# A change to a kernel

A Trainium2 kernel in raw Bass. Each change is traced through the code before it is run; then its result is given, and at the end why.

## The inputs

From the reference program:

~~~python
D_MODEL = 1024
BATCH = 1
SEQ = 512
DEPTH = 2
GRID_W = 64
CTX_LEN = 256
EPS = 1e-6
N_MOD = 6
HY_WIDTH = 512
HY_ORDER = 2
HY_BANDS = 16
HY_EMB = 1 + 2 * HY_BANDS
HY_FFN = 64
SHORT_K = 3
HY_FAST_DECAY = 0.3
HY_SLOW_DECAY = 1.5
HY_TARGET = 1e-2
MLA_HEADS = 8
QK_NOPE = 64
QK_ROPE = 32
V_DIM = 64
Q_LORA = 384
KV_LORA = 256
ROPE_PAIRS = QK_ROPE // 4
ROPE_BASE = 10000.0
ATTN_SCALE = (QK_NOPE + QK_ROPE) ** -0.5
Q_BLOCK = 128
N_GROUPS = 8
EXP_PER_GROUP = 8
N_EXPERTS = N_GROUPS * EXP_PER_GROUP
TOP_K = 2
D_EXPERT = 256
MOE_BLOCK = 128
HY_COLS = (HY_ORDER + 1) * HY_WIDTH
MLA_END = HY_COLS + Q_LORA + KV_LORA + QK_ROPE
IN_COLS = MLA_END + 2 * D_MODEL
kernel_name = "hyena_mla_hier_moe_dit_trunk"
~~~

The reference program's inputs, by name, type and shape:

~~~text
x: float32 [1, 512, 1024]
c: float32 [1, 1024]
ctx: float32 [1, 256, 1024]
c_ctx: float32 [1024]
w_ada: float32 [2, 1024, 6144]
b_ada: float32 [2, 6144]
norm1_g: float32 [2, 1024]
w_in: float32 [2, 1024, 4256]
q_norm_g: float32 [2, 384]
kv_norm_g: float32 [2, 256]
w_uq: float32 [2, 384, 768]
w_ukv: float32 [2, 256, 1024]
sc_w: float32 [2, 3, 1536]
sc_b: float32 [2, 1536]
flt_w1: float32 [2, 33, 64]
flt_b1: float32 [2, 64]
flt_freq: float32 [2, 64]
flt_w2: float32 [2, 64, 64]
flt_b2: float32 [2, 64]
flt_w3: float32 [2, 64, 2048]
flt_bias: float32 [2, 2, 512]
w_hy_o: float32 [2, 512, 1024]
w_mla_o: float32 [2, 512, 1024]
w_out: float32 [2, 1024, 1024]
norm2_g: float32 [2, 1024]
w_router_g: float32 [2, 1024, 8]
b_router_g: float32 [2, 8]
w_router_e: float32 [2, 1024, 64]
b_router_e: float32 [2, 64]
w_gate_e: float32 [2, 64, 1024, 256]
w_up_e: float32 [2, 64, 1024, 256]
w_down_e: float32 [2, 64, 256, 1024]
final_g: float32 [1024]
~~~

## The kernel

This version passes the check below. Parts that the changes do not touch are left out, as marked.

~~~python
import math
from contextlib import ExitStack, contextmanager
import concourse.bass as bass
from concourse import mybir
import numpy as np
F32 = mybir.dt.float32
I32 = mybir.dt.int32
ACT = mybir.ActivationFunctionType
ALU = mybir.AluOpType
AX = mybir.AxisListType
P = 128
D = 1024
KC = D // P
SEQ, CTX = 512, 256
TOK = SEQ + CTX
XT, CT = SEQ // P, CTX // P
# ... lines 17 to 20 left out
GRID_W = 64
HW = 512
HC = HW // P
# ... lines 24 to 29 left out
QC, KVC = QL // P, KVL // P
# ... lines 31 to 43 left out
R_G1, R_G2, R_ADA, R_QG, R_KVG, R_SCW, R_SCB = 0, 8, 16, 64, 67, 69, 105
R_FB = 117
R_ALL = 125
RG_C, RG_CC, RG_ALL = 0, 8, 16
def layout_constants():
# ... lines 49 to 52 left out
    for name, n in (("x", SEQ), ("c", CTX)):
        half = np.arange(n // 2)
# ... lines 55 to 66 left out
    r, col = np.meshgrid(np.arange(rows), np.arange(GRID_W), indexing="ij")
# ... lines 68 to 88 left out
def stage(nc, name, signals, buffers=()):
    with ExitStack() as ctx:
        mine = {n: ctx.enter_context(nc.sbuf_tensor(f"{name}_{n}", shape, dt[0] if dt else F32))
                for n, shape, *dt in buffers}
        sems = {n: nc.alloc_semaphore(f"{name}_{n}") for n in signals}
        with nc.Block() as block:
            yield block, {**mine, **sems}
        nc.clear_and_free_semaphores(list(sems.values()))
        nc.all_engine_barrier()
class Chain:
    def __init__(self, eng, sem, start=0):
        self.eng, self.sem, self.n = eng, sem, start
# ... lines 101 to 116 left out
ADA_RING, ADA_COLS = 4, 512
def of_layer(l):
    return slice(l * FFN, (l + 1) * FFN)
def ada_load(sp, a, w, loaded, g):
    l, blk = divmod(g, N_MOD * D // ADA_COLS)
    src = a["w_ada"].rearrange("l (c p) n -> l p c n", p=P)[l, :, :, blk * ADA_COLS:(blk + 1) * ADA_COLS]
    sp.dma_start(w[:, g % ADA_RING], src).then_inc(loaded[g % ADA_RING], 16)
def prepare_stage(nc, m, a, consts, dram, rows_l, rows_g):
# ... lines 125 to 129 left out
    NI = len(items)
    NF = 2 * HC
    first_ada = [RING]
    for _, _, t, _ in items:
# ... lines 134 to 136 left out
    tiles = [n // P for n in lengths]
    turned = [2 * sum(tiles[:k]) for k in range(NI + 1)]
# ... lines 139 to 157 left out
    with stage(nc, "prep", sems, bufs) as (block, s):
        loaded, h_out = [s[f"ada{k}_in"] for k in range(RING)], [s["h0_out"], s["h1_out"]]
        taps_of, f, out, ss, rn = s["g"], s["f"], s["out"], s["ss"], s["rn"]
        angle, turns = (out[:, i].rearrange("p a b n -> p (a b n)")[:, 0:TOK] for i in range(2))
        def bank(n):
# ... lines 163 to 167 left out
        def _(sp):
# ... lines 169 to 190 left out
            for t in range(TT):
                src = a["x"][0, t * P:(t + 1) * P] if t < XT else a["ctx"][0, (t - XT) * P:(t - XT + 1) * P]
                sp.dma_start(m.resid[:, t], src).then_inc(m.tokens_in, 16)
        @block.tensor
        def _(pe):
# ... lines 196 to 219 left out
            def taps(k):
# ... lines 221 to 312 left out
        def _(act):
# ... lines 314 to 324 left out
            def backward(k):
                act.wait_ge(s["inverse_done"], k + 1)
                for q in range(HC):
                    b = taps_of[:, k % 2, 1, q, 0:lengths[k]]
                    nc.scalar.mul(b, b, rn[:, k % 2, HC + q:HC + q + 1]).then_inc(s["t_done"], 1)
            def turned_out(k):
                if k:
                    act.wait_ge(s["sin_done"], first_unit[k])
                    act.wait_ge(s["cos_done"], first_unit[k])
                for g in range(0, 2 * tiles[k], 2):
                    part, j = divmod(g, tiles[k])
                    act.wait_ge(s["tr_done"], turned[k] + g + 1)
                    nc.scalar.activation(f[:, part, j], m.ps[:, bank(place["turn", k, g])], ACT.Copy).then_inc(s["tr_evac_a"], 1)
            def other(k, j, part):
# ... lines 339 to 343 left out
                nc.scalar.activation(s["other"][:, part], m.ps[:, 6 + part], ACT.Copy).then_inc(s["other_done"], 1)
            def evacuate(g):
# ... lines 346 to 348 left out
                nc.scalar.activation(s["rows"][:, g % 2], m.ps[:, g % 2], ACT.Copy).then_inc(s["rows_evac"], 1)
            for at, n, src in rows_g:
                act.dma_start(s["table"][at:at + n, DEPTH], src).then_inc(s["c_in"], 16)
            act.dma_start(m.ident[:], consts["ident"]).then_inc(s["c_in"], 16)
            for at, n, src in rows_l:
                act.dma_start(s["table"][at:at + n, 0:DEPTH], src).then_inc(s["rows_in"], 16)
# ... lines 355 to 401 left out
        def _(pool):
            for unit, (k, j) in enumerate(units):
                i, l, t, o = items[k]
                pool.wait_ge(s["cos_folded"], unit + 1)
                pool.wait_ge(s["sin_folded"], unit + 1)
                pool.dma_start(dram["h"][l][t][o, :, :, j], out[:, unit % 2]).then_inc(h_out[unit % 2], 16)
            for r in range(2):
                pool.wait_ge(h_out[r], 16 * (len(units) // 2))
        @block.vector
        def _(dve):
            link = Chain(dve, s["dve"])
            def decayed(k):
                i, l, t, o = items[k]
                if k >= 2:
                    dve.wait_ge(s["tr_done"], turned[k - 1])
# ... lines 417 to 421 left out
                    nc.vector.tensor_tensor(taps_of[:, k % 2, e, q, 0:lengths[k]], m.ps[:, bank(place["taps", k, g]), 0:lengths[k]],
                                            s[f"decay{t}"][:, q], ALU.mult).then_inc(s["f_done"], 1)
# ... lines 424 to 431 left out
            def combine(k):
                g, n = taps_of[:, k % 2], lengths[k]
                for q in range(HC):
                    dve.wait_ge(s["t_done"], HC * k + q + 1)
                    last = nc.vector.scalar_tensor_tensor(g[:, 0, q, 0:n], g[:, 0, q, 0:n], rn[:, k % 2, q:q + 1], g[:, 1, q, 0:n], ALU.mult, ALU.add)
                last.then_inc(s["combined"], 1)
            def split(k):
                i, l, t, o = items[k]
                g, n, col = taps_of[:, k % 2], lengths[k], R_FB + o * HC
# ... lines 441 to 443 left out
            def turned_out(k):
                if k:
                    dve.wait_ge(s["sin_done"], first_unit[k])
                    dve.wait_ge(s["cos_done"], first_unit[k])
                for g in range(1, 2 * tiles[k], 2):
                    part, j = divmod(g, tiles[k])
                    dve.wait_ge(s["tr_done"], turned[k] + g + 1)
                    nc.vector.tensor_copy(f[:, part, j], m.ps[:, bank(place["turn", k, g])]).then_inc(s["tr_evac_v"], 1)
            def fold(k, j, part):
# ... lines 453 to 459 left out
                nc.vector.tensor_tensor(out[:, unit % 2, 1, part], m.ps[:, 4 + part], s["other"][:, part],
                                        ALU.subtract).then_inc(s[folded], 1)
# ... lines 462 to 532 left out
def first_norm_stage(nc, m, dram, prefetch):
    streams = spans(True)
    work = [(t, at // P + j) for t, at, n in streams for j in range(n // P)]
    NT = len(work)
    sems = ["sq_done", "chain", "root_done", "diag_done", "tr_done", "evac_a", "evac_v", "mod_turned", "mod_kept"]
# ... lines 538 to 540 left out
    with stage(nc, "norm1", sems, bufs) as (block, s):
        @block.sync
        def _(sp):
            sp.wait_ge(s["mod_kept"], 1)
            for l in range(DEPTH):
                sp.dma_start(dram["mod"][l].rearrange("t m (c p) -> (t m c) p", p=P), s["mod"][:, l]).then_inc(m.mod_rows, 16)
            sp.dma_start(dram["gain"].rearrange("l t k (c p) -> (l t k c) p", p=P), s["mod"][0:4 * DEPTH * KC, 2]).then_inc(m.mod_rows, 16)
            prefetch(sp)
        @block.scalar
        def _(act):
# ... lines 551 to 559 left out
            def keep(t, at, n, past):
                for c in range(0, KC, 2):
                    act.wait_ge(s["tr_done"], past)
                    nc.scalar.activation(m.u[:, c, at:at + n], m.ps[:, c, 0:n], ACT.Identity, scale=m.gain[:, 0, t, 0, c:c + 1],
                                         bias=m.mod[:, 0, t, c:c + 1]).then_inc(s["evac_a"], 1)
            act.wait_ge(s["mod_turned"], 1)
            for k, n in ((0, 2 * N_MOD * KC), (1, 2 * N_MOD * KC), (2, 4 * DEPTH * KC)):
                last = nc.scalar.activation(s["mod"][0:n, k], m.ps[0:n, 7, k * P:(k + 1) * P], ACT.Copy)
# ... lines 568 to 576 left out
        def _(pe):
            for l in range(DEPTH):
                nc.tensor.transpose(m.ps[0:2 * N_MOD * KC, 7, l * P:(l + 1) * P], m.mod[:, l].rearrange("p t n -> p (t n)"), m.ident[:])
            nc.tensor.transpose(m.ps[0:4 * DEPTH * KC, 7, 2 * P:3 * P], m.gain.rearrange("p l t k c -> p (l t k c)"),
                                m.ident[:]).then_inc(s["mod_turned"], 1)
            pe.wait_ge(s["mod_kept"], 1)
            for j, (t, tile) in enumerate(work):
                at = streams[t][1] // P
                pe.wait_ge(s["diag_done"], j + 1)
                if t and tile == at:
                    pe.wait_ge(s["evac_a"], KC // 2)
                    pe.wait_ge(s["evac_v"], KC // 2)
                for c in range(KC):
                    last = nc.tensor.matmul(m.ps[:, c, (tile - at) * P:(tile - at + 1) * P], m.resid[:, tile, c * P:(c + 1) * P], s["diag"][:, j % 2],
                                            start=True, stop=True)
                last.then_inc(s["tr_done"], 1)
        @block.vector
        def _(dve):
            link = Chain(dve, s["chain"])
            def scale(j):
# ... lines 597 to 601 left out
                if j >= 2:
                    dve.wait_ge(s["tr_done"], j - 1)
                nc.vector.tensor_scalar_mul(s["diag"][:, j % 2], m.ident[:], r).then_inc(s["diag_done"], 1)
            def keep(t, at, n, past):
                for c in range(1, KC, 2):
                    dve.wait_ge(s["tr_done"], past)
                    nc.vector.tensor_scalar(m.u[:, c, at:at + n], m.ps[:, c, 0:n], m.gain[:, 0, t, 0, c:c + 1], m.mod[:, 0, t, c:c + 1],
                                            ALU.mult, ALU.add).then_inc(s["evac_v"], 1)
            for j in range(2, NT + 2):
                scale(j - 2)
                if j - 1 in ended:
                    keep(*ended[j - 1], j - 1)
BLEND_SIGNALS = ["g_in", *(f"y{j}_in" for j in range(TT)), "weights_spread", "sum_done", "gain_done", "added", "sq_done", "chain", "root_done", "scaled",
                 "tr_done", "evac_a", "evac_v", "out_done", "out_stored"]
ACT_CHUNKS = 4
def blend(nc, m, l, a, dram, s, homes, streams, out):
    work = [(t, at // P + j) for t, at, n in streams for j in range(n // P)]
    NT = len(work)
# ... lines 620 to 629 left out
        for t, _, _ in streams:
# ... lines 631 to 633 left out
    def sync(sp):
        sp.wait_ge(s["late_done"], 1)
        for j, (t, tile) in enumerate(work):
# ... lines 637 to 644 left out
    def gpsimd(pool):
        for j, (t, tile) in enumerate(work):
            for k in range(2):
                nc.gpsimd.tensor_scalar(spread[:, j, k], m.ident[:], m.weight[:, k, tile:tile + 1], None, ALU.mult).then_inc(s["weights_spread"], 1)
    def tensor(pe):
        def sums(j):
# ... lines 651 to 654 left out
            for half in range(2):
                for k in range(2):
                    last = nc.tensor.matmul(m.ps[:, 2 * (j % 2) + half], spread[:, j, k], y[j][:, k, half * 512:(half + 1) * 512],
                                            start=k == 0, stop=k == 1)
            last.then_inc(s["sum_done"], 1)
        def turn(j):
# ... lines 661 to 666 left out
            last.then_inc(s["tr_done"], 1)
# ... lines 668 to 672 left out
    def scalar(act):
# ... lines 674 to 681 left out
        def scale(j):
            act.wait_ge(s["chain"], 5 * j + 5)
            if j >= 2:
                act.wait_ge(s["tr_done"], j - 1)
            nc.scalar.mul(scaled[:, j % 2], m.resid[:, work[j][1]], r[:, j:j + 1]).then_inc(s["scaled"], 1)
        def keep(j):
            t, tile = work[j]
            act.wait_ge(s["tr_done"], j + 1)
            for c in range(ACT_CHUNKS):
                last = nc.scalar.activation(homes["u"][:, c, tile * P:(tile + 1) * P], m.ps[:, 4 + 2 * (j % 2) + c // 4, (c % 4) * P:(c % 4 + 1) * P],
                                            ACT.Identity, scale=m.gain[:, l + 1, t, 0, c:c + 1], bias=m.mod[:, l + 1, t, c:c + 1])
            last.then_inc(s["evac_a"], 1)
        nc.scalar.activation(tmp[:, 0:1], m.ones[:, 0:1], ACT.Sqrt)
        for j in range(NT + 2):
            if 1 <= j <= NT:
                root(j - 1)
                if not final:
                    scale(j - 1)
# ... lines 700 to 703 left out
    def vector(dve):
# ... lines 705 to 721 left out
        def keep(j):
            t, tile = work[j]
            dve.wait_ge(s["tr_done"], j + 1)
# ... lines 725 to 729 left out
            nc.vector.scalar_tensor_tensor(homes["o"][:, j], m.resid[:, work[j][1]], r[:, j:j + 1], homes["fg"][:], ALU.mult, ALU.mult).then_inc(s["out_done"], 1)
        dve.wait_ge(s["g_in"], 16 * (len(streams) + final))
        for j in range(NT + 2):
            if 1 <= j <= NT:
                variance(j - 1)
            if j < NT:
                gate(j)
            if 1 <= j <= NT:
                refine(j - 1)
            if j < NT:
                add(j)
            if 1 <= j <= NT and final:
                output(j - 1)
            if j >= 2 and not final:
                keep(j - 2)
    lanes.early_loads, lanes.sync, lanes.gpsimd, lanes.tensor, lanes.scalar, lanes.vector = early_loads, sync, gpsimd, tensor, scalar, vector
    return lanes
def hyena_in_loads(w_in, l, early, g):
    w, loaded = early
    def run(sp):
        sp.dma_start(w[:, g % 2], w_in[l].rearrange("(c p) n -> p c n", p=P)[:, :, g * HW:(g + 1) * HW]).then_inc(loaded[g % 2], 16)
    return run
def hyena_in_stage(nc, m, l, w_in, streams, early, then):
# ... lines 753 to 773 stand in the diff
                    pe.wait_ge(s["tr_evac"], 2 * i)
                for t, at, n in streams:
                    by_parity = s["conv"][:, i % 2, at:at + n].rearrange("p (x r q) -> p q x r", r=P, q=2)
                    for j in range(n // P):
# ... lines 778 to 842 stand in the diff
def conv_load(sp, early, name, l, o, consts, dram):
    buf, loaded = early[name]
    kind, t = name[:-1], int(name[-1])
    src = dram["h"][l][t][o] if kind == "h" else consts[f"{kind}_{'xc'[t]}"].rearrange("e (j p) k -> p e j k", p=P)
    sp.dma_start(buf[:], src).then_inc(loaded, 16)
def latent_units(l):
    kv, q = range(QC, QC + KVC), range(QC)
    x, c = spans(True)
    if l < DEPTH - 1:
        units = [(i, *part) for i in (*kv, *q) for part in (x, c)]
        upon_forward = {0: [0], 1: [1], 2: [2], 3: [3], 4: [4], 5: [5], 6: [6], 7: [7]}
        upon_inverse = {6: [8], 7: [9]}
    else:
        units = [(i, *part) for i in kv for part in (x, c)] + [(i, *x) for i in q]
        upon_forward = {0: [0], 1: [1], 2: [3], 3: [5]}
        upon_inverse = {0: [2], 1: [4], 2: [6]}
    return units, upon_forward, upon_inverse
def latent_loads(sp, l, w_in, latent, k):
    w, loaded = latent["w"], latent["in"]
    cols = slice(QL, QL + KVL) if k else slice(0, QL)
    sp.dma_start(w[:, :, cols], w_in[l].rearrange("(c p) n -> p c n", p=P)[:, :, Q0:KR0][:, :, cols]).then_inc(loaded[k], 16)
def conv_stage(nc, m, l, streams, consts, dram, early, w_in, latent):
    HALF = HW // 2
    jobs = [(t, at, n, o, half) for o in range(2) for t, at, n in streams for half in range(2)]
    NJ = len(jobs)
    order0 = {(t, half): i for i, (t, _, _, o, half) in enumerate(jobs) if o == 0}
# ... lines 869 to 876 left out
    with stage(nc, f"conv{l}", sems, bufs) as (block, s):
        data = {**early, **{name: (s[name], s[f"{name}_in"]) for name in own}}
        @block.sync
        def _(sp):
            latent_loads(sp, l, w_in, latent, 1)
            for name in own:
                conv_load(sp, data, name, l, 0, consts, dram)
            latent_loads(sp, l, w_in, latent, 0)
            for t, _, _ in streams:
                sp.wait_ge(s["dve"], 2 * order0[t, 1] + 1)
                conv_load(sp, data, f"h{t}", l, 1, consts, dram)
        @block.tensor
        def _(pe):
            def forward(i):
                t, at, n, o, half = jobs[i]
                J, tok0, cols = n // P // 2, at // P, slice(half * HALF, (half + 1) * HALF)
                src = m.x1 if o else m.v
                dft, loaded = data[f"dft{t}"]
                pe.wait_ge(loaded, 16)
                if o:
                    pe.wait_ge(s["evac"], order0[t, half] + 1)
                if i >= 1:
                    pe.wait_ge(s["z_done"], i)
                for j in range(J):
                    for e in range(4):
                        for x in range(J):
                            last = nc.tensor.matmul(m.ps[:, 2 * j + e // 2, (e % 2) * HALF:(e % 2 + 1) * HALF],
                                                    dft[:, e, x, j * P:(j + 1) * P],
                                                    src[:, tok0 + PARITY[e] * J + x, cols], start=x == 0, stop=x == J - 1)
                last.then_inc(s["fwd_done"], 1)
            def inverse(i):
                t, at, n, o, half = jobs[i]
# ... lines 909 to 915 left out
                for q in range(2 * J if o == 0 else 2):
                    for parity in (range(2) if o else (q // J,)):
                        parts = ((0, 0), (1, 3)) if parity == 0 else ((0, 2), (1, 1))
                        k = 0
                        for part, e in parts:
                            for x in range(J):
                                if o == 0:
                                    out, lhs, rhs = (m.ps[:, b + q // 2, (q % 2) * HALF:(q % 2 + 1) * HALF],
                                                     mat[:, e, x, (q % J) * P:(q % J + 1) * P], y[:, parity, x, part])
                                else:
                                    out, lhs, rhs = (m.ps[:, b + q, parity * n // 2:(parity + 1) * n // 2],
                                                     y[:, parity, x, part, q * P:(q + 1) * P], mat[:, e, x])
                                last = nc.tensor.matmul(out, lhs, rhs, start=k == 0, stop=k == 2 * J - 1)
# ... lines 929 to 949 left out
        def _(act):
            def raws(of):
                for n in of:
                    i, t, at, size = units[n]
                    raw = latent["kv"][:, i - QC] if i >= QC else latent["q"][:, i]
                    act.wait_ge(s["latent_done"], n + 1)
                    nc.scalar.activation(raw[:, at:at + size], m.ps[:, 6 + n % 2, 0:size], ACT.Copy).then_inc(s["raw_done"], 1)
            for i, (t, at, n, o, half) in enumerate(jobs):
                J = n // P // 2
                act.wait_ge(s["fwd_done"], i + 1)
                if i >= 1:
                    act.wait_ge(s["z_done"], i)
                nc.scalar.activation(s["other"][:, 0:J], m.ps[:, 1:2 * J:2], ACT.Copy).then_inc(s["other_done"], 1)
                raws(upon_forward.get(i, ()))
                if i >= 1:
                    raws(upon_inverse.get(i - 1, ()))
            raws(upon_inverse.get(NJ - 1, ()))
        @block.gpsimd
        def _(pool):
            for i, (t, at, n, o, half) in enumerate(jobs):
                J = n // P // 2
                pool.wait_ge(s["u_done"], i + 1)
                u = s["u"][:, :, 0:J]
                nc.gpsimd.tensor_tensor(u[:, :, :, 0], u[:, :, :, 0], u[:, :, :, 1], ALU.add).then_inc(s["sine_done"], 1)
        @block.vector
        def _(dve):
            link = Chain(dve, s["dve"])
            def products(i):
                t, at, n, o, half = jobs[i]
                J = n // P // 2
# ... lines 980 to 982 left out
                h = transfer[:, :, :, :, half * HALF:(half + 1) * HALF]
# ... lines 984 to 987 left out
                first, other = m.ps[:, 0:2 * J:2], s["other"][:, 0:J]
                nc.vector.tensor_tensor(z[:, 0].rearrange("p j c n -> p j (c n)"), first, other, ALU.add)
                nc.vector.tensor_tensor(z[:, 1].rearrange("p j c n -> p j (c n)"), first, other, ALU.subtract).then_inc(s["z_done"], 1)
# ... lines 991 to 997 left out
            def sums(i):
                t, at, n, o, half = jobs[i]
                J = n // P // 2
                w, u, y = s["t"][:, :, 0:J], s["u"][:, :, 0:J], s["y"][:, i % 2, :, 0:J]
                link(nc.vector.tensor_tensor(w[:, :, :, 0], w[:, :, :, 0], w[:, :, :, 1], ALU.subtract))
                nc.vector.tensor_tensor(y[:, 0, :, 0], w[:, 0, :, 0], w[:, 1, :, 0], ALU.add)
                nc.vector.tensor_tensor(y[:, 1, :, 0], w[:, 0, :, 0], w[:, 1, :, 0], ALU.subtract)
                dve.wait_ge(s["sine_done"], i + 1)
                nc.vector.tensor_tensor(y[:, 0, :, 1], u[:, 0, :, 0], u[:, 1, :, 0], ALU.subtract)
                nc.vector.tensor_tensor(y[:, 1, :, 1], u[:, 0, :, 0], u[:, 1, :, 0], ALU.add).then_inc(s["y_done"], 1)
                dve.wait_ge(s["y_done"], i + 1)
            def gate(i):
                t, at, n, o, half = jobs[i]
                dve.wait_ge(s["inv_done"], i + 1)
                b = 4
                if o == 0:
                    x = m.x1[:, at // P:(at + n) // P, half * HALF:(half + 1) * HALF]
                    got = m.ps[:, b:b + n // P // 2].rearrange("p b (q c) -> p (b q) c", q=2)
                    nc.vector.tensor_tensor(x, got, x, ALU.mult).then_inc(s["evac"], 1)
                else:
                    for c in range(2):
                        out, x = (z[:, 2 * half + c, at:at + n].rearrange("p (x q) -> p q x", q=2) for z in (m.yh, m.x2))
# ... lines 1020 to 1027 left out
def qkv_stage(nc, m, l, w_in, w_ukv, consts, streams_q, latent, values, then):
# ... lines 1029 to 1032 left out
    src = w_in[l].rearrange("(c p) n -> p c n", p=P)
    wv, wv_in = values
    with stage(nc, f"qkv{l}", ["wkr_in", "rope_in", "zeroed", "swapped", "mm_done", "sq_done",
# ... lines 1036 to 1045 left out
        def _(sp):
            sp.wait_ge(s["zeroed"], 1)
            sp.dma_start(s["wkr"][:, :, NOPE:QK], src[:, :, KR0:G0]).then_inc(s["wkr_in"], 16)
            sp.dma_start(m.rope[:], consts["rope"]).then_inc(s["rope_in"], 16)
            for c in range(KVC):
                v_cols = w_ukv[l, c * P:(c + 1) * P].rearrange("p (h k) -> p h k", h=HEADS)[:, :, NOPE:NOPE + VD]
                sp.dma_start(wv[:, c], v_cols).then_inc(wv_in, 16)
            then(sp)
        @block.gpsimd
        def _(pool):
            nc.gpsimd.memset(s["wkr"][:], 0.0).then_inc(s["zeroed"], 1)
            pool.wait_ge(s["zeroed"], 1)
            nc.gpsimd.memset(m.key[NOPE:QK, :, 0:SEQ], 0.0).then_inc(s["key_zeroed"], 1)
            pool.wait_ge(s["key_zeroed"], 1)
            pool.wait_ge(s["wkr_in"], 16)
            raw = s["wkr"][:, :, NOPE:QK].rearrange("p c (a h k) -> p c a h k", a=2, h=2)
            swap = s["wkr"][:, :, QK:P].rearrange("p c (a h k) -> p c a h k", a=2, h=2)
            for h in range(2):
                for a in range(2):
                    nc.gpsimd.tensor_copy(swap[:, :, a, h], raw[:, :, a, 1 - h]).then_inc(s["swapped"], 1)
        @block.tensor
        def _(pe):
            def sums(k):
                first, past = ((0, QC), (QC, QC + KVC))[k]
# ... lines 1070 to 1082 left out
            def rotary(t, at, size):
# ... lines 1084 to 1086 left out
                last.then_inc(s["mm_done"], 1)
# ... lines 1088 to 1095 left out
        def _(act):
            nc.scalar.mul(s["g"][:], m.cols[:, l, R_QG:R_QG + QC], SCALE)
            def root(turn, k):
                act.wait_ge(s["dve"], 5 * turn + 1)
                part = slice(k * NQ, k * NQ + tiles_of[k])
                nc.scalar.activation(s["r"][:, part], s["var"][:, part], ACT.Sqrt).then_inc(s["root_done"], 1)
            for i in order:
                n = sum(n for _, _, n in streams(i))
                nc.scalar.activation(s["sq"][:, i, 0:n], raw_of(i)[:, 0:n], ACT.Square).then_inc(s["sq_done"], 1)
            root(0, 1)
            root(1, 0)
        @block.vector
        def _(dve):
# ... lines 1109 to 1129 left out
            dve.wait_ge(s["mm_done"], 1)
# ... lines 1131 to 1135 left out
            dve.wait_ge(s["mm_done"], 2)
# ... lines 1137 to 1139 left out
def attention_loads(eng, l, i, a, early):
    wq, wk, loaded = early
    wq_src = a["w_uq"][l].rearrange("(c p) (h k) -> p c h k", p=P, k=QK)
    wk_src = a["w_ukv"][l].rearrange("(c p) (h k) -> p c h k", p=P, k=NOPE + VD)
    def run(h):
        eng.dma_start(wq[:, h, :, 0:QK], wq_src[:, :, i * 2 + h]).then_inc(loaded[h], 16)
        eng.dma_start(wk[:, h], wk_src[:, :, i * 2 + h, 0:NOPE]).then_inc(loaded[h], 16)
    return run
def attention_stage(nc, m, l, a, streams_q, early, values_w, then):
# ... lines 1149 to 1154 left out
        for at, k0, nk in ((0, 0, TOK), (GQ, 0, TOK)) + (((SEQ, SEQ, CTX),) if ctx_q else ()):
# ... lines 1156 to 1168 left out
    wq, wk, loaded = early
    wv, wv_in = values_w
    first = (("v", 0), ("v", 1), ("p", 0), ("v", 2), ("p", 1), ("v", 3), ("p", 2), ("v", 4), ("p", 3), ("v", 5)) + ((("p", 4),) if ctx_q else ())
    with stage(nc, f"attn{l}", ["swapped", "key_copied", "v_done", "v_evac", "proj_done", "rot_done", "proj_act", "rotated",
# ... lines 1173 to 1185 left out
        def _(sp):
            for i in range(1, NPAIR):
                for h in range(2):
                    sp.wait_ge(s["proj_done"], NK * i)
                    attention_loads(sp, l, i, a, early)(h)
            then(sp)
        @block.gpsimd
        def _(pool):
# ... lines 1194 to 1201 left out
            def rotate(i, h):
                pool.wait_ge(s["rot_done"], 2 * i + h + 1)
                nc.gpsimd.tensor_tensor(s["q"][QK:P, i % 2, h, 0:SEQ], s["t"][QK:P, h, 0], s["t"][QK:P, h, 1], ALU.add).then_inc(s["rotated"], 1)
# ... lines 1205 to 1209 left out
            nc.gpsimd.tensor_copy(s["key"][NOPE:P, :, 0:SEQ], m.key[NOPE:P, :, 0:SEQ]).then_inc(s["key_copied"], 1)
            pool.wait_ge(s["key_copied"], 1)
            nc.gpsimd.tensor_copy(s["key"][NOPE:QK, :, SEQ:TOK], m.key[NOPE:QK, :, SEQ:TOK]).then_inc(s["key_copied"], 1)
# ... lines 1213 to 1266 left out
            def transposes(u):
                nk = units[u][6]
                pe.wait_ge(s["norm_done"], u + 1)
                if u == 0:
                    pe.wait_ge(s["v_evac"], TT)
                if u >= 1:
                    pe.wait_ge(s["ta_done"], u)
                    pe.wait_ge(s["tv_done"], u)
                na = act_share(nk)
                for k in range(nk // P):
                    kb = k if k < na else k - na
                    last = nc.tensor.transpose(m.ps[:, 4 if k < na else 5, kb * P:(kb + 1) * P], s["p"][:, u % 4, k * P:(k + 1) * P], m.ident[:])
                last.then_inc(s["tr_done"], 1)
# ... lines 1280 to 1406 left out
    w, loaded = early
    for at, n, src, col in ((0, KC, a["w_in"], G0), (KC, KC, a["w_in"], G0 + D), (2 * KC, HC, a["w_hy_o"], 0),
                            (2 * KC + HC, HC, a["w_mla_o"], 0)):
        eng.dma_start(w[:, b, at:at + n], src[l].rearrange("(c p) n -> p c n", p=P)[:, :, bass.ds(i * (2 * P) + (b * P + col), P)]
                      ).then_inc(loaded[b], 16)
def merge_stage(nc, m, l, a, streams, early, then):
    n_tok = sum(n for _, _, n in streams)
    H, KH = n_tok // 2, KC // 2
    w, loaded = early
    X, Y, Z, W = range(4)
    u = m.u
    u11, u12, u21, u22 = (u[:, k * KH:(k + 1) * KH, n * H:(n + 1) * H] for k in range(2) for n in range(2))
    with stage(nc, f"merge{l}", ["t1_done", "t2_done", "t3_done", "t4_done", "s1_done", "s2_done", "s3_done", "s4_done",
# ... lines 1420 to 1423 left out
        t1, t2, t3, t4 = u12, s["t2"][:], s["t3"][:], s["t4"][:]
        def blocks(c):
            a11, a12, a21, a22 = (w[:, c % 2, k * KH:(k + 1) * KH] for k in range(4))
            s1, s2, s4 = (s["s"][:, c % 2, k] for k in range(3))
# ... lines 1428 to 1431 left out
        def _(sp):
            for c in range(2, KC):
                sp.wait_ge(s["p4_done"], c - 1)
                sp.wait_ge(s["branches_done"], c - 1)
                merge_loads(sp, l, c // 2, c % 2, a, early)
            then(sp)
        @block.gpsimd
        def _(pool):
            def weight_sums(c):
                a11, a12, a21, a22, s1, s2, s3, s4 = blocks(c)
                pool.wait_ge(loaded[c % 2], 64 * (c // 2 + 1))
                nc.gpsimd.tensor_tensor(s1, a21, a22, ALU.add).then_inc(s["s1_done"], 1)
                pool.wait_ge(s["s1_done"], c + 1)
                nc.gpsimd.tensor_tensor(s2, s1, a11, ALU.subtract).then_inc(s["s2_done"], 1)
                pool.wait_ge(s["s2_done"], c + 1)
                nc.gpsimd.tensor_tensor(s3, a11, a21, ALU.subtract).then_inc(s["s3_done"], 1)
                nc.gpsimd.tensor_tensor(s4, a12, s2, ALU.subtract).then_inc(s["s4_done"], 1)
# ... lines 1449 to 1459 left out
        def _(pe):
            def product(bank, lhs, rhs):
                for k in range(KH):
                    ins = nc.tensor.matmul(m.ps[:, bank, 0:H], lhs[:, k], rhs[:, k], start=k == 0, stop=k == KH - 1)
                return ins
            def gate_products(c):
                a11, a12, a21, a22, s1, s2, s3, s4 = blocks(c)
# ... lines 1467 to 1532 left out
        def _(dve):
            nc.vector.tensor_tensor(t3, u22, u12, ALU.subtract).then_inc(s["t3_done"], 1)
            dve.wait_ge(s["t3_done"], 1)
            nc.vector.tensor_tensor(t1, u12, u11, ALU.subtract).then_inc(s["t1_done"], 1)
            dve.wait_ge(s["t1_done"], 1)
            nc.vector.tensor_tensor(t2, u22, t1, ALU.subtract).then_inc(s["t2_done"], 1)
            dve.wait_ge(s["t2_done"], 1)
            nc.vector.tensor_tensor(t4, u21, t2, ALU.subtract).then_inc(s["t4_done"], 1)
# ... lines 1541 to 1545 left out
            for c in range(KC):
                g, p1, p5 = gates(c), s["p1"][:, c % 2], s["p5"][:, c % 2]
# ... lines 1548 to 1551 left out
                nc.vector.tensor_tensor(g[:, 1], m.ps[:, Y, 0:H], p1, ALU.add).then_inc(s["u2_done"], 1)
# ... lines 1553 to 1555 left out
                nc.vector.tensor_tensor(g[:, 0], m.ps[:, X, 0:H], p1, ALU.add).then_inc(s["c11_done"], 1)
# ... lines 1557 to 1559 left out
                nc.vector.tensor_tensor(p1, m.ps[:, Y, 0:H], g[:, 1], ALU.add).then_inc(s["u3_done"], 1)
                dve.wait_ge(s["u3_done"], c + 1)
                dve.wait_ge(s["p5_kept"], c + 1)
                nc.vector.tensor_tensor(g[:, 1], g[:, 1], p5, ALU.add).then_inc(s["u4_done"], 1)
                nc.vector.tensor_tensor(g[:, 3], p1, p5, ALU.add).then_inc(s["c22_done"], 1)
                dve.wait_ge(s["p3_done"], c + 1)
                dve.wait_ge(s["u4_done"], c + 1)
                nc.vector.tensor_tensor(g[:, 1], m.ps[:, Z, 0:H], g[:, 1], ALU.add).then_inc(s["c12_done"], 1)
                dve.wait_ge(s["p4_done"], c + 1)
                nc.vector.tensor_tensor(g[:, 2], m.ps[:, W, 0:H], p1, ALU.add).then_inc(s["c21_done"], 1)
            products(KC - 1)
def out_loads(eng, l, w_out, early):
    w, loaded = early
# ... lines 1573 to 1576 left out
    NT = len(work)
    R = NG + NE
    w, loaded = early
# ... lines 1580 to 1586 left out
        def _(sp):
            sp.wait_ge(m.mod_rows, 16 * (DEPTH + 1))
            for t, _, _ in streams:
                for k, src in enumerate((mod_row(dram, l, t, 2), gain_row(dram, l, t, 1), mod_row(dram, l, t, 3))):
                    sp.dma_start(s["g"][:, t, k], src).then_inc(s["g_in"], 16)
            then(sp)
            for j, (t, tile) in enumerate(work):
                sp.wait_ge(s["utok_done"], j + 1)
                sp.dma_start(dram["u"][tile * P:(tile + 1) * P], s["utok"][:, j % 2]).then_inc(u_out[j % 2], 16)
            for k in range(2):
                sp.wait_ge(u_out[k], 16 * (NT // 2))
# ... lines 1598 to 1628 left out
        def _(act):
            for j, (t, tile) in enumerate(work):
                act.wait_ge(s["added"], j + 1)
                if j >= 1:
                    act.wait_ge(s["sq_done"], j)
                nc.scalar.activation(s["t"][:], m.resid[:, tile], ACT.Square, accum_out=s["ss"][:, j:j + 1]).then_inc(s["sq_done"], 1)
                act.wait_ge(s["chain"], 5 * j + 1)
                nc.scalar.activation(s["r"][:, j:j + 1], s["var"][:, j:j + 1], ACT.Sqrt).then_inc(s["root_done"], 1)
                act.wait_ge(s["tr_done"], j + 1)
                if j >= 1:
                    act.wait_ge(s["lg_done"], j)
                nc.scalar.activation(s["ut"][:], m.ps[:, 4:6].rearrange("p b (c q) -> p (b c) q", q=P), ACT.Copy).then_inc(s["ut_done"], 1)
# ... lines 1641 to 1669 left out
def chip_memory(nc, ctx):
    def sb(name, shape, dtype=F32):
        return ctx.enter_context(nc.sbuf_tensor(name, shape, dtype))
# ... lines 1673 to 1683 left out
    m.ps = ctx.enter_context(nc.psum_tensor("ps", [P, 8, 512], F32))
    return m
def mixers(nc, m, l, a, consts, dram, late, begun):
    last = l == DEPTH - 1
    streams = spans(not last)
# ... lines 1689 to 1760 left out
    loaded = picks["router_in"]
# ... lines 1762 to 1767 left out
def router_stage(nc, m, l, streams, picks, then):
    n_tok = sum(n for _, _, n in streams)
    NT = n_tok // P
# ... lines 1771 to 1773 left out
    bias, triu, lg = picks["bias"], picks["triu"], picks["lg"]
# ... lines 1775 to 1784 left out
        def _(pe):
            pe.wait_ge(s["hot_done"], 1)
            nc.tensor.matmul(m.ps[:, 6, 0:NT * NE], triu[:], s["both"][:].rearrange("p t e -> p (t e)"), start=True, stop=False)
            nc.tensor.matmul(m.ps[:, 6, 0:NT * NE], m.ones[:], s["before"][:, 0:NT].rearrange("p t e -> p (t e)"), start=False, stop=True)
            last = nc.tensor.matmul(m.ps[:, 7, 0:NE], m.ones[:], s["before"][:, NT], start=True, stop=True)
            last.then_inc(s["rank_done"], 1)
            pe.wait_ge(s["slots_done"], 1)
            for k in range(2):
                for j in range(NT):
                    last = nc.tensor.matmul(m.ps[0:SLOTS, 0, 0:NE], s["slot"][:, k, j], s["tag"][:, k, j],
                                            start=k == 0 and j == 0, stop=k == 1 and j == NT - 1)
            last.then_inc(s["table_done"], 1)
        @block.scalar
        def _(act):
            act.wait_ge(s["exps"], 1)
            nc.scalar.activation(s["e"][:], s["e"][:], ACT.Exp).then_inc(s["exps"], 1)
            act.wait_ge(s["exps"], 3)
            nc.scalar.activation(s["ex"][:], s["ex"][:], ACT.Exp).then_inc(s["exps"], 1)
# ... lines 1803 to 1842 left out
            link(nc.vector.tensor_tensor(s["before"][:, 1], s["before"][:, 0], s["both"][:, 0], ALU.add))
            for j in range(1, NT):
                last = nc.vector.tensor_tensor(s["before"][:, j + 1], s["before"][:, j], s["both"][:, j], ALU.add)
# ... lines 1846 to 1898 left out
        last = nc.tensor.transpose(ps[:, c * SLOTS:(c + 1) * SLOTS], src.rearrange("p (q c) -> p c q", c=n)[:, c], ident[0:SLOTS, 0:SLOTS])
# ... lines 1900 to 1908 left out
def moe_stage(nc, m, l, a, dram, ring, homes, streams, picks, out):
    slots, gu_in, down_in = ring
    wgu, wd = [gate_up_part(w) for w in slots], [down_part(w) for w in slots]
    n_tok = sum(n for _, _, n in streams)
    NT = n_tok // P
# ... lines 1914 to 1933 left out
        def rounds(eng, body, after_first=None):
# ... lines 1935 to 1946 left out
        def _(sp):
            def next_gate_up(j, b):
                wait(sp, s["gu_done"], j - (RU - 1))
                load_gate_up(sp, a, l, j, slots[b], gu_in[b])
            def next_down(j, b):
                wait(sp, s["down_done"], j - (RU - 1))
                load_down(sp, a, l, j, slots[b], down_in[b])
            next_gate_up(RU, 0)
            with sp.Fori(1, NE // RU) as i:
                for b in range(1, RU + 1):
                    next_gate_up(i * RU + b, b % RU)
                    next_down(i * RU + b - 1, b - 1)
            for j in range(NE // RU * RU + 1, NE):
                next_gate_up(j, j % RU)
                next_down(j - 1, (j - 1) % RU)
            next_down(NE - 1, (NE - 1) % RU)
            joined.early_loads(sp)
            late.sync(sp)
            joined.sync(sp)
# ... lines 1966 to 2087 left out
                link(nc.vector.scalar_tensor_tensor(s["at"][:], s["q"][:], -float(SLOTS), pos[:, :, 0:NT], ALU.mult, ALU.add))
# ... lines 2089 to 2216 left out
def experts(nc, m, l, a, consts, dram, late, out_early, out):
    streams = spans(l < DEPTH - 1)
    n_tok = sum(n for _, _, n in streams)
    with ExitStack() as whole:
# ... lines 2221 to 2235 left out
        m.rows = whole.enter_context(nc.sbuf_tensor(f"rows{l}", [P, NE + overflow_blocks(TOK)], I32))
        picks = {name: whole.enter_context(nc.sbuf_tensor(f"pick_{name}{l}", shape, F32))
                 for name, shape in (("sel", [P, 2, TT, NE]), ("pos", [P, 2, TT]), ("cnt", [P, NE]), ("iota", [P, IOTA_COLS]))}
        picks["router_in"] = nc.alloc_semaphore(f"router_in{l}")
        with ExitStack() as until_moe:
            for name, shape in (("wr", [P, KC, NG + NE]), ("bias", [P, NG + NE]), ("triu", [P, P]), ("lg", [P, n_tok // P, NG + NE])):
                picks[name] = until_moe.enter_context(nc.sbuf_tensor(f"pick_{name}{l}", shape, F32))
# ... lines 2243 to 2254 left out
def trunk(nc, a, consts, out):
    with ExitStack() as ctx:
        m = chip_memory(nc, ctx)
        dram = {"u": nc.dram_tensor("rows_in", [TOK, D], F32).ap(), "y": nc.dram_tensor("rows_out", [A_ALL, D], F32).ap(),
                "mod": nc.dram_tensor("mod_rows", [DEPTH, 2, N_MOD, D], F32).ap(), "gain": nc.dram_tensor("gain_rows", [DEPTH, 2, 2, D], F32).ap(),
# ... lines 2260 to 2270 left out
def kernel(**inputs):
# ... lines 2272 to 2278 left out
    for name, value in layout_constants().items():
        arrays[f"const_{name}"] = value
        consts[name] = nc.dram_tensor(f"const_{name}", value.shape, F32, kind="ExternalInput").ap()
# ... lines 2282 to 2285 left out
~~~

## The check

Each version is built for the chip and then run in the instruction-level simulator with its race detector on. The run must end, and the outputs must be finite and agree with the reference within bounds. A version can fail by a data race, a semaphore race, a deadlock, NaN or inf, wrong values, a read of memory that it has not written, or a refusal by the build. The simulator fills memory that was never written with NaN and refuses most reads of bytes that still belong to an earlier tile.

## Change 1, to the kernel above

~~~diff
--- before.py
+++ after.py
@@ -753,21 +753,54 @@
     n_tok = sum(n for _, _, n in streams)
     tiles = n_tok // P
     NT = 3 * HC
-    PAD = TOK + 4
-    first = {0: 1, 1: SEQ + 3}
+    NP = NT // 2
+    H, KH = n_tok // 2, KC // 2
+    B1, B6, B5, B4, B2, B3 = 0, 1, 2, 3, 6, 7
     w, loaded = early
-    with stage(nc, f"hyin{l}", ["mm_done", "p_done", "mid_done", "conv_done", "zeroed", "taps",
+    u11, u12, u21, u22 = (m.u[:, k * KH:(k + 1) * KH, n * H:(n + 1) * H] for k in range(2) for n in range(2))
+    with stage(nc, f"hyin{l}", ["t1_done", "t2_done", "t3_done", "t4_done", "s1_done", "s2_done", "s3_done", "s4_done",
+                                "p1_done", "p2_done", "p3_done", "p4_done", "p5_done", "p6_done", "p7_done", "p1_kept",
+                                "c11_done", "u2_done", "u4_done", "c12_done", "u3_done", "c22_done", "c21_done", "mid_done", "conv_done", "taps",
                                 "tr_done", "tr_evac"],
-               [("p", [P, 2, PAD]), ("conv", [P, 2, TOK])]) as (block, s):
+               [("t", [P, 4, KH, H]), ("s", [P, 3, KH, P]), ("p1", [P, H]), ("c", [P, 2, 2, n_tok]), ("conv", [P, 2, TOK])]) as (block, s):
+        t1, t2, t3, t4 = (s["t"][:, k] for k in range(4))
+        s1, s2, s4 = (s["s"][:, k] for k in range(3))
         def col(row, i):
             return m.cols[:, l, row + i:row + i + 1]
+        def weights(i):
+            g, at = i // 2, (i % 2) * 2 * P
+            return (w[:, g % 2, k * KH:(k + 1) * KH, at + half * P:at + (half + 1) * P] for half in range(2) for k in range(2))
+        def weights_in(eng, i):
+            g = i // 2
+            eng.wait_ge(loaded[g % 2], 16 * (g // 2 + 1))
+        def before(eng, name, n):
+            if n > 0:
+                eng.wait_ge(s[name], n)
         @block.sync
         def _(sp):
-            sp.wait_ge(s["mm_done"], HC)
+            sp.wait_ge(s["p4_done"], 2)
             hyena_in_loads(w_in, l, early, 2)(sp)
             then(sp)
+        @block.gpsimd
+        def _(pool):
+            for i in range(NP):
+                a11, a12, a21, a22 = weights(i)
+                weights_in(pool, i)
+                before(pool, "p5_done", i)
+                nc.gpsimd.tensor_tensor(s1, a21, a22, ALU.add).then_inc(s["s1_done"], 1)
+                pool.wait_ge(s["s1_done"], i + 1)
+                before(pool, "p6_done", i)
+                nc.gpsimd.tensor_tensor(s2, s1, a11, ALU.subtract).then_inc(s["s2_done"], 1)
+                pool.wait_ge(s["s2_done"], i + 1)
+                before(pool, "p3_done", i)
+                nc.gpsimd.tensor_tensor(s4, a12, s2, ALU.subtract).then_inc(s["s4_done"], 1)
+                nc.gpsimd.tensor_tensor(a21, a11, a21, ALU.subtract).then_inc(s["s3_done"], 1)
         @block.tensor
         def _(pe):
+            def product(bank, lhs, rhs):
+                for k in range(KH):
+                    ins = nc.tensor.matmul(m.ps[:, bank, 0:H], lhs[:, k], rhs[:, k], start=k == 0, stop=k == KH - 1)
+                return ins
             def transposes(i):
                 pe.wait_ge(s["conv_done"], i + 1)
                 if i >= 1:
@@ -778,65 +811,116 @@
                         parity, x = divmod(j, n // P // 2)
                         last = nc.tensor.transpose(m.ps[:, 4 + t, j * P:(j + 1) * P], by_parity[:, parity, x], m.ident[:])
                 last.then_inc(s["tr_done"], 1)
-            for i in range(NT):
-                if i % HC == 0:
-                    g = i // HC
-                    pe.wait_ge(loaded[g % 2], 16 * (g // 2 + 1))
-                if i >= 2:
-                    pe.wait_ge(s["p_done"], i - 1)
-                    pe.wait_ge(s["mid_done"], i - 1)
-                for t, at, n in streams:
-                    for c in range(KC):
-                        last = nc.tensor.matmul(m.ps[:, 2 * (i % 2) + t, 0:n], w[:, (i // HC) % 2, c, (i % HC) * P:(i % HC + 1) * P],
-                                                m.u[:, c, at:at + n], start=c == 0, stop=c == KC - 1)
-                last.then_inc(s["mm_done"], 1)
-                if 1 <= i <= 2 * HC:
-                    transposes(i - 1)
+            for i in range(NP):
+                a11, a12, s3, a22 = weights(i)
+                turned = 1 <= i <= HC
+                weights_in(pe, i)
+                before(pe, "u3_done", i)
+                product(B1, a11, u11).then_inc(s["p1_done"], 1)
+                before(pe, "c11_done", i)
+                product(B2, a12, u21).then_inc(s["p2_done"], 1)
+                pe.wait_ge(s["s4_done"], i + 1)
+                before(pe, "c12_done", i)
+                product(B3, s4, u22).then_inc(s["p3_done"], 1)
+                pe.wait_ge(s["s2_done"], i + 1)
+                pe.wait_ge(s["t2_done"], 1)
+                before(pe, "u2_done", i)
+                product(B6, s2, t2).then_inc(s["p6_done"], 1)
+                if turned:
+                    transposes(2 * i - 2)
+                pe.wait_ge(s["s1_done"], i + 1)
+                pe.wait_ge(s["t1_done"], 1)
+                before(pe, "u4_done", i)
+                before(pe, "c22_done", i)
+                product(B5, s1, t1).then_inc(s["p5_done"], 1)
+                pe.wait_ge(s["s3_done"], i + 1)
+                pe.wait_ge(s["t3_done"], 1)
+                pe.wait_ge(s["p1_kept"], i + 1)
+                product(B1, s3, t3).then_inc(s["p7_done"], 1)
+                pe.wait_ge(s["t4_done"], 1)
+                before(pe, "c21_done", i)
+                product(B4, a22, t4).then_inc(s["p4_done"], 1)
+                if turned:
+                    transposes(2 * i - 1)
         @block.scalar
         def _(act):
-            act.wait_ge(s["zeroed"], 1)
-            for i in range(NT):
-                if 2 <= i <= 2 * HC + 1:
-                    k = i - 2
-                    act.wait_ge(s["tr_done"], k + 1)
-                    dst = m.v if k < HC else m.x1
-                    for half in range(2):
-                        a, b = 4 * half, min(4 * half + 4, tiles)
-                        if a < b:
-                            ins = nc.scalar.activation(dst[:, a:b, (k % HC) * P:(k % HC + 1) * P],
-                                                       m.ps[:, 4 + half, 0:(b - a) * P].rearrange("p (j c) -> p j c", c=P),
-                                                       ACT.Copy)
-                            ins.then_inc(s["tr_evac"], 1 if tiles > 4 else 2)
-                act.wait_ge(s["mm_done"], i + 1)
-                if i >= 2:
-                    act.wait_ge(s["conv_done"], i - 1)
-                for t, at, n in streams:
-                    last = nc.scalar.activation(s["p"][:, i % 2, first[t]:first[t] + n], m.ps[:, 2 * (i % 2) + t, 0:n], ACT.Copy)
-                last.then_inc(s["p_done"], 1)
-                dst = s["conv"][:, i % 2] if i < 2 * HC else m.x2[:, i - 2 * HC]
-                if 2 <= i < 2 * HC:
-                    act.wait_ge(s["tr_done"], i - 1)
-                for t, at, n in streams:
-                    last = nc.scalar.activation(dst[:, at:at + n], m.ps[:, 2 * (i % 2) + t, 0:n], ACT.Identity,
-                                                scale=col(R_SCW + NT, i), bias=col(R_SCB, i))
-                last.then_inc(s["mid_done"], 1)
+            def turned_out(k):
+                act.wait_ge(s["tr_done"], k + 1)
+                dst = m.v if k < HC else m.x1
+                for half in range(2):
+                    a, b = 4 * half, min(4 * half + 4, tiles)
+                    if a < b:
+                        ins = nc.scalar.activation(dst[:, a:b, (k % HC) * P:(k % HC + 1) * P],
+                                                   m.ps[:, 4 + half, 0:(b - a) * P].rearrange("p (j c) -> p j c", c=P),
+                                                   ACT.Copy)
+                        ins.then_inc(s["tr_evac"], 1 if tiles > 4 else 2)
+            def middle(k):
+                dst = s["conv"][:, k % 2] if k < 2 * HC else m.x2[:, k - 2 * HC]
+                if 2 <= k < 2 * HC:
+                    act.wait_ge(s["tr_done"], k - 1)
+                nc.scalar.activation(dst[:, 0:n_tok], s["c"][:, (k // 2) % 2, k % 2], ACT.Identity,
+                                     scale=col(R_SCW + NT, k), bias=col(R_SCB, k)).then_inc(s["mid_done"], 1)
+            for i in range(NP):
+                act.wait_ge(s["p1_done"], i + 1)
+                before(act, "c21_done", i)
+                nc.scalar.activation(s["p1"][:], m.ps[:, B1, 0:H], ACT.Copy).then_inc(s["p1_kept"], 1)
+                if i >= 1:
+                    act.wait_ge(s["c22_done"], i)
+                    middle(2 * i - 1)
+                if 1 <= i <= HC:
+                    turned_out(2 * i - 2)
+                act.wait_ge(s["c12_done"], i + 1)
+                middle(2 * i)
+                if 1 <= i <= HC:
+                    turned_out(2 * i - 1)
+            middle(NT - 1)
         @block.vector
         def _(dve):
-            nc.vector.memset(s["p"][:], 0.0).then_inc(s["zeroed"], 1)
-            for i in range(NT):
-                dst = s["conv"][:, i % 2] if i < 2 * HC else m.x2[:, i - 2 * HC]
-                dve.wait_ge(s["mid_done"], i + 1)
-                dve.wait_ge(s["p_done"], i + 1)
-                for k, tap in enumerate((0, 2)):
+            nc.vector.tensor_tensor(t3, u22, u12, ALU.subtract).then_inc(s["t3_done"], 1)
+            nc.vector.tensor_tensor(t1, u12, u11, ALU.subtract).then_inc(s["t1_done"], 1)
+            dve.wait_ge(s["t1_done"], 1)
+            nc.vector.tensor_tensor(t2, u22, t1, ALU.subtract).then_inc(s["t2_done"], 1)
+            dve.wait_ge(s["t2_done"], 1)
+            nc.vector.tensor_tensor(t4, u21, t2, ALU.subtract).then_inc(s["t4_done"], 1)
+            p1 = s["p1"][:]
+            def short_conv(k):
+                src, dst = s["c"][:, (k // 2) % 2, k % 2], s["conv"][:, k % 2] if k < 2 * HC else m.x2[:, k - 2 * HC]
+                dve.wait_ge(s["mid_done"], k + 1)
+                for tap in (0, 2):
                     for t, at, n in streams:
-                        f = first[t] + tap - 1
-                        last = nc.vector.scalar_tensor_tensor(dst[:, at:at + n], s["p"][:, i % 2, f:f + n],
-                                                              col(R_SCW + tap * NT, i), dst[:, at:at + n],
-                                                              ALU.mult, ALU.add)
-                    if k == 0:
+                        out, shifted = (at + 1, at) if tap == 0 else (at, at + 1)
+                        last = nc.vector.scalar_tensor_tensor(dst[:, out:out + n - 1], src[:, shifted:shifted + n - 1],
+                                                              col(R_SCW + tap * NT, k), dst[:, out:out + n - 1], ALU.mult, ALU.add)
+                    if tap == 0:
                         last.then_inc(s["taps"], 1)
-                        dve.wait_ge(s["taps"], i + 1)
+                        dve.wait_ge(s["taps"], k + 1)
                 last.then_inc(s["conv_done"], 1)
+            for i in range(NP):
+                c = s["c"][:, i % 2]
+                c11, c12, c21, c22 = c[:, 0, 0:H], c[:, 0, H:2 * H], c[:, 1, 0:H], c[:, 1, H:2 * H]
+                if i >= 2:
+                    dve.wait_ge(s["mid_done"], 2 * i - 2)
+                dve.wait_ge(s["p1_kept"], i + 1)
+                dve.wait_ge(s["p2_done"], i + 1)
+                nc.vector.tensor_tensor(c11, m.ps[:, B2, 0:H], p1, ALU.add).then_inc(s["c11_done"], 1)
+                if i >= 1:
+                    short_conv(2 * i - 1)
+                dve.wait_ge(s["p6_done"], i + 1)
+                nc.vector.tensor_tensor(c21, m.ps[:, B6, 0:H], p1, ALU.add).then_inc(s["u2_done"], 1)
+                dve.wait_ge(s["p5_done"], i + 1)
+                dve.wait_ge(s["u2_done"], i + 1)
+                nc.vector.tensor_tensor(c12, m.ps[:, B5, 0:H], c21, ALU.add).then_inc(s["u4_done"], 1)
+                dve.wait_ge(s["p3_done"], i + 1)
+                dve.wait_ge(s["u4_done"], i + 1)
+                nc.vector.tensor_tensor(c12, m.ps[:, B3, 0:H], c12, ALU.add).then_inc(s["c12_done"], 1)
+                dve.wait_ge(s["p7_done"], i + 1)
+                nc.vector.tensor_tensor(p1, m.ps[:, B1, 0:H], c21, ALU.add).then_inc(s["u3_done"], 1)
+                dve.wait_ge(s["u3_done"], i + 1)
+                nc.vector.tensor_tensor(c22, m.ps[:, B5, 0:H], p1, ALU.add).then_inc(s["c22_done"], 1)
+                dve.wait_ge(s["p4_done"], i + 1)
+                nc.vector.tensor_tensor(c21, m.ps[:, B4, 0:H], p1, ALU.add).then_inc(s["c21_done"], 1)
+                short_conv(2 * i)
+            short_conv(NT - 1)
 def conv_shape(name):
     n = (SEQ, CTX)[int(name[-1])]
     return [P, 2, n // P // 2, 2, HW] if name[0] == "h" else [P, 4, n // P // 2, n // 2]
~~~

### Trace

1. Hunks in order.
 - Setup: `PAD` and `first` go. `NP`, `H`, `KH` and banks `B1, B6, B5, B4, B2, B3 = 0, 1, 2, 3, 6, 7` arrive. Buffer `p` is replaced by `t`, `s`, `p1` and `c`; `conv` stays. Many semaphores are new.
 - Helpers `weights`, `weights_in`, `before`; sync now waits `p4_done` 2.
 - A new gpsimd block forms s1, s2, s4 and overwrites a21 with s3.
 - Tensor: 12 direct products become 6 trips of seven products, with transposes between them.
 - Scalar: copies P1 to `p1`, then runs `middle` and `turned_out` on the new schedule.
 - Vector: t1 to t4, seven combinations per trip, and `short_conv` reading `c` instead of padded `p`.

2. Algebra. `weights` yields a11, a12, a21, a22 with half as the output row and k as the inner half; at i=3, g=1 and at=256, so the columns are tiles 6 and 7, equal to 2i and 2i+1. T4 is u21 − t2, so C21 = U3 + a22·t4 carries the right sign. C12 = P1+P6+P5+P3 and C22 = P1+P6+P7+P5 are the Winograd forms. The convolution adds src[at..] to out at+1 for tap 0, and src[at+1..] to out at for tap 2, n−1 columns each. That equals the former zero padding at each stream's ends. Values are right if ordering holds.

3. Shapes and space. With 768 tokens H is 384, under the 512 fp32 columns of a bank. New buffers take 24576+6144+1536+12288+6144 = 50688 bytes per partition, where 12320 stood before. The other allocations are in left-out lines, so the total cannot be formed. GpSimd operands are all SBUF, which is legal since the Trainium skill's PSUM page forbids GpSimd only on PSUM.

4. Can the g=2 load overwrite slot 0 while it is in use? Sync waits `p4_done` 2, the last weight read of trip 1. PE had earlier waited `s4_done` 2 and `s3_done` 2, so the pool's reads and its in-place a21 write also precede. Trip 4 then waits `loaded[0]` at 16*(2//2+1)=32. Closed.

5. Pool reuse at trip i: s1 waits `p5_done` i, s2 `p6_done` i, s4 `p3_done` i. Does the s2 write meet the previous trip's s4 read of s2? `p5_done` i comes from PE after it waited `s4_done` i, so that read has finished. The a21 overwrite follows the `s1_done` wait, which covers s1's read of a21. Closed.

6. PSUM banks. Bank 0: P1 of trip i waits `u3_done` i; P7 waits `p1_kept` i+1. Bank 6 waits `c11_done` i, bank 7 `c12_done` i, bank 1 `u2_done` i, bank 2 both `u4_done` and `c22_done` i, bank 3 `c21_done` i. Each is the reader of the previous product in that bank. Banks 4 and 5 keep `tr_evac` 2*i in `transposes`, and `turned_out` still adds 2 per call. No collision found.

7. Vector chains. t2 waits t1, t4 waits t2, and PE waits each of t1 to t4 before its product. Within a trip, u2 to u4, u4 to c12, u3 to c22 and c21 each have a wait. `p1` is rewritten by ACT only after `before(act, "c21_done", i)`; c21 is the last reader. Slot reuse of `c` at i=2 waits `mid_done` 2, meaning both halves of trip 0 have been read by ACT. In `short_conv` the second tap waits `taps` k+1. Closed.

8. Does the schedule deadlock? Trip 0: ACT keeps P1, DVE does c11 to c21, ACT does middle(0) after `c12_done` 1, and DVE ends with short_conv(0). Trip 1: ACT has `c21_done` 1 and `c22_done` 1 and runs middle(1); DVE does c11, then short_conv(1) on `mid_done` 2. PE does transposes(0) on `conv_done` 1 after P6, then P5, P7, P4, then transposes(1) on `conv_done` 2 and `tr_evac` 2. ACT's turned_out(0) precedes its `c12_done` 2 wait and needs only transposes(0). Trip 4: middle(7) waits `tr_done` 6, from PE trip 3; short_conv(7) gives `conv_done` 8 for transposes(7). All advance.

9. Who orders ACT's reads of `c` after DVE's writes? Even k=2i: `act.wait_ge(s["c12_done"], i + 1)`. c12 is later than c11 on VectorE, whose queue the skill's PSUM page calls strict FIFO, so the first row is complete. Odd k=2i−1, inside the loop: `before(act, "c21_done", i)` and `act.wait_ge(s["c22_done"], i)`. Both halves of row 1 are covered for k=1, 3, 5, 7, 9.

10. The remaining odd tile is k=11, called after the loop as `middle(NT - 1)`. What does it wait for? Inside `middle`, the only wait stands under `if 2 <= k < 2 * HC`, that is k from 2 to 7; k=11 takes none. The loop's last trip, i=5, waits `p1_done` 6, `c21_done` 5, `c22_done` 5 and `c12_done` 6, then runs middle(10). It never waits `c22_done` 6 or `c21_done` 6.

11. Bytes met: middle(11) reads `s["c"][:, (11 // 2) % 2, 11 % 2]` = c[:, 1, 1], all 768 columns in layer 0. DVE trip 5 has c = c[:, 1]. c21 is c[:, 1, 1, 0:384], holding u2 until the last write on `p4_done` 6. c22 is c[:, 1, 1, 384:768], written after `p7_done` 6 and `u3_done` 6. Both writes come after c12 in DVE program order, so `c12_done` 6 does not include them.

12. Could another path order them? middle(10) waits nothing from DVE after c12. DVE's own wait on `mid_done` 12 in short_conv(11) stands after the writes and points the other way. `turned_out` is not called at i=5. So ACT's read and DVE's two writes are unordered on every schedule; after middle(10) ACT could also pick up u2 and trip 3's c22.

13. Weighing: the algebra, banks, pool reuse and progress close. The unprotected final `middle(NT - 1)` is certain in each layer, and the race detector should meet it as an unordered SBUF write and read before any output comparison. A space refusal cannot be formed from the printed lines and ranks below. Forecast: data race on `c`, row 1 of slot 1.

Verdict before the run: it fails with a data race (chance of passing: 4 in 100).

### Result

The version failed with a data race.

~~~text
RaceCondition: Single-core race (core 0)
WRITE(hyin0_c) without proper synchronization with prior op READ(hyin0_c) which is Activation instruction #219, but this WRITE is only synchronized with Activation instructions through #217.
Prior Instruction I-2565 : ACT Activation out=[dt.float32@x20_set+2304:[[3072, 128], [1, 768]]] in=[dt.float32@hyin0_c_set+2304:[[3072, 128], [1, 768]], dt.float32@cols_set+116:[[250, 128], [1, 1]], dt.float32@cols_set+92:[[250, 128], [1, 1]], 0] func=ActivationFunctionType.Identity  update:S[hyin0_mid_done]++1
Current Instruction I-2737 : DVE TensorTensor wait:S[hyin0_u3_done]>=6 out=[dt.float32@hyin0_c_set+2688:[[3072, 128], [1, 384]]] in=[dt.float32@ps_set+1024:[[4096, 128], [1, 384]], dt.float32@hyin0_p1_set:[[384, 128], [1, 384]]] op=AluOpType.add  update:S[hyin0_c22_done]++1
~~~

## Trying a fix

Steps 10 to 12 found this fault. The message pairs I-2737, DVE's sixth `c22` write (waiting `u3_done` 6, offset 2688), with I-2565, the `middle(11)` read of 768 columns from offset 2304. The final call needs `c21_done` 6; as VectorE's later write, `c21` also covers `c22`.

~~~diff
--- before.py
+++ after.py
@@ -874,4 +874,5 @@
                 if 1 <= i <= HC:
                     turned_out(2 * i - 1)
+            act.wait_ge(s["c21_done"], NP)
             middle(NT - 1)
         @block.vector
~~~

The wait puts `middle(11)` behind DVE's last write to `c` in trip 5, and the earlier `c22` write completes before it in the same queue. That write needs `p4_done` 6 and nothing that ACT issues after the wait, so no cycle forms; `short_conv(11)` follows `mid_done` 12. No space is added. What remains is a fault that the race hid, such as values out of bounds or a race in the smaller last layer; the traced waits make that unlikely. Chance of passing: 90 in 100.

The patched version passed the check.

The pass confirms that the wait removes the reported race and that no second fault shows under the checker; the patched version was not run on a chip. It cures the fault: the read needs both halves final, so no needless order is added and only the unsafe overlap of `middle(11)` with the last two writes goes. The printed code shows no other call of `middle` without its wait.

## Why change 1 failed

The deciding rule is in the code, and the Trainium skill's overview states it: engines run in parallel and only semaphores order them. Before the change both of ACT's passes over a tile read straight from PSUM, and `act.wait_ge(s["mm_done"], i + 1)` stood in the one loop over all 12 tiles, with no call after it. A chip could meet the same fault: `x2` may get wrong values (not run).

The trace in hindsight. Steps 10 to 12 decided it and hold. Recounted: 50688 and 12320 bytes, k from 2 to 7, slot 1 row 1, trip 3 as the stale owner. Step 3's space total rested on left-out allocations; the run got past the build, which settles that doubt. Step 13's "certain in each layer" follows from the code, since `NT` does not depend on the layer, but the message shows it for `hyin0` only. The loop's `act.wait_ge(s["c22_done"], i)`, named in step 9, is redundant beside `before(act, "c21_done", i)`, because c21 follows c22 on DVE; the patched version keeps it. The other orderings are those of steps 4 to 9, so the pass supports their closing under the checker.

To carry over. When a software-pipelined loop defers a tile's consumer to the next trip, check that the copy of that call after the loop is also ordered after its producers on the other engines: by a wait with the count for the last trip, or by an earlier wait that already covers those writes.
